# A change to a kernel

A Trainium2 kernel in Tile. Each change is traced through the code before it is run; then its result is given, and at the end why.

## The inputs

From the reference program:

~~~python
D_MODEL = 1024
BATCH = 1
SEQ = 512
DEPTH = 2
MIX_WIDTH = D_MODEL
POOL_WIDTH = MIX_WIDTH // 4
POOL_WINDOWS = (2, 4, 8, 16)
POOL_GROUPS = len(POOL_WINDOWS)
POOL_GROUP_DIM = POOL_WIDTH // POOL_GROUPS
HEAD_DIM = 64
ATTN_WIDTH = MIX_WIDTH - POOL_WIDTH
N_HEADS = ATTN_WIDTH // HEAD_DIM
DILATED_PATTERNS = ((128, 1), (512, 4), (2048, 16))
ROPE_THETA = 500000.0
ROPE_DIM = HEAD_DIM // 4
D_FF = 2816
IN_PROJ_WIDTH = POOL_WIDTH + 3 * ATTN_WIDTH
NORM_EPS = 1e-6
MASK_VALUE = -1e30
kernel_name = "hybrid_pool_dilated_attn_macaron_encoder"
_drawn_inputs = setup_inputs
def setup_inputs(seed: int = 0) -> dict:
    key = jax.random.key(seed)
    ks = jax.random.split(key, 20)
    f32 = jnp.float32
    def normal(k, shape, fan_in):
        return jax.random.normal(k, shape, f32) * (fan_in ** -0.5)
    def gain(k, shape):
        return jnp.ones(shape, f32) + 0.02 * jax.random.normal(k, shape, f32)
    x = jax.random.normal(ks[0], (BATCH, SEQ, D_MODEL), f32)
    start = jax.random.randint(ks[1], (BATCH, 1), 0, 4096, dtype=jnp.int32)
    positions = start + jnp.arange(SEQ, dtype=jnp.int32)[None, :]
    return {
        "x": x,
        "positions": positions,
        "ffn1_norm": gain(ks[2], (DEPTH, D_MODEL)),
        "ffn1_w_gate": normal(ks[3], (DEPTH, D_MODEL, D_FF), D_MODEL),
        "ffn1_w_up": normal(ks[4], (DEPTH, D_MODEL, D_FF), D_MODEL),
        "ffn1_w_down": normal(ks[5], (DEPTH, D_FF, D_MODEL), D_FF),
        "mix_norm": gain(ks[6], (DEPTH, D_MODEL)),
        "w_in": normal(ks[7], (DEPTH, D_MODEL, IN_PROJ_WIDTH), D_MODEL),
        "pool_w": normal(ks[8], (DEPTH, POOL_GROUPS, POOL_GROUP_DIM, POOL_GROUP_DIM), POOL_GROUP_DIM),
        "pool_scale": gain(ks[9], (DEPTH, POOL_WIDTH)),
        "w_out": normal(ks[10], (DEPTH, MIX_WIDTH, D_MODEL), MIX_WIDTH),
        "ffn2_norm": gain(ks[11], (DEPTH, D_MODEL)),
        "ffn2_w_gate": normal(ks[12], (DEPTH, D_MODEL, D_FF), D_MODEL),
        "ffn2_w_up": normal(ks[13], (DEPTH, D_MODEL, D_FF), D_MODEL),
        "ffn2_w_down": normal(ks[14], (DEPTH, D_FF, D_MODEL), D_FF),
        "final_norm": gain(ks[15], (D_MODEL,)),
    }
def setup_inputs(seed=0):
    import zlib
    import numpy as np
    out = dict(_drawn_inputs(seed))
    spreads = {}
    factors = {'ffn1_norm': 4.724,
     'mix_norm': 4.619,
     'pool_scale': 5.179,
     'ffn2_norm': 5.742,
     'final_norm': 2.864}
    for name, (base, spread) in spreads.items():
        noise = np.random.default_rng([zlib.crc32(name.encode()), seed]).standard_normal(out[name].shape)
        drawn = base * np.exp(spread * noise) if base else spread * noise
        out[name] = __import__('jax').numpy.asarray(drawn.astype(out[name].dtype))
    for name, factor in factors.items():
        out[name] = (out[name] * factor).astype(out[name].dtype)
    return out
~~~

## The kernel

This version passes the check below.

~~~python
import math
from contextlib import ExitStack
import numpy as np
import concourse.bass as bass
import concourse.tile as tile
from concourse import mybir
from concourse._compat import with_exitstack
F32 = mybir.dt.float32
F32R = mybir.dt.float32r
I32 = mybir.dt.int32
AF = mybir.ActivationFunctionType
ALU = mybir.AluOpType
P = 128
S = 512
D = 1024
DEPTH = 2
KD = D // P
FF = 2816
NF = FF // P
HD = 64
NH = 12
NPAIR = NH // 2
AW = NH * HD
PW = 256
EPS = 1e-6
BIG = -1.0e30
PATTERNS = ((128, 1), (512, 4), (2048, 16))
POOL_WINDOWS = (2, 4, 8, 16)
INV_FREQ = [1.0, 0.1939227432012558, 0.03760603070259094, 0.007292664609849453,
            0.0014142135623842478, 0.00027424818836152554, 5.3182957344688475e-05,
            1.0313385246263351e-05]
GW = S + 3 * P
FG = (((0, 6), (6, 11)), ((11, 17), (17, 22)))
TWO_PI = 2.0 * math.pi
C1 = 6.28125
C2 = float(np.float32(np.int32(round((TWO_PI - C1) * 2.0**21)) / 2.0**21))
C3 = TWO_PI - C1 - C2
MAGIC = 1.5 * 2.0**23
SWAP = [(i + 8 if i < 8 else i - 8 if i < 16 else i) for i in range(32)]
def shape_constants():
    p = np.arange(P)
    x = np.arange(GW)
    delta = np.abs(p[:, None] + 3 * P - x[None, :])
    count = np.zeros(delta.shape, np.int64)
    for window, dil in PATTERNS:
        count += (delta <= window // 2) & (delta % dil == 0)
    bias = np.full(delta.shape, BIG, np.float64)
    bias[count > 0] = 8.0 * np.log(count[count > 0])
    pos = np.arange(S)
    icnt = np.zeros((P, 2, S), np.float32)
    for g, w in enumerate(POOL_WINDOWS):
        lo = np.maximum(pos - w // 2, 0)
        hi = np.minimum(pos + w - 1 - w // 2, S - 1)
        icnt[(g % 2) * 64:(g % 2) * 64 + 64, g // 2, :] = 1.0 / (hi - lo + 1)
    col = np.zeros((P, 2), np.float32)
    for r in range(P):
        d = r % HD
        if d < 16:
            col[r, 0] = INV_FREQ[d % 8]
            col[r, 1] = -1.0 if d < 8 else 1.0
    return bias.astype(np.float32), icnt, col, np.eye(P, dtype=np.float32)
@with_exitstack
def trunk(ctx: ExitStack, tc: tile.TileContext, a: dict):
    nc = tc.nc
    const = ctx.enter_context(tc.tile_pool(name="const", bufs=1))
    sb = ctx.enter_context(tc.tile_pool(name="sb", bufs=1))
    psum = ctx.enter_context(tc.tile_pool(name="psum", bufs=1, space=bass.MemoryType.PSUM))
    NW, NT = 24, 28
    def t4(shape, dt, name):
        return sb.tile(shape, dt, tag="t4", name=name, bufs=NW)
    def t2(shape, dt, name):
        return sb.tile(shape, dt, tag="t2", name=name, bufs=NT)
    def t3(shape, dt, name):
        return sb.tile(shape, dt, tag="t3", name=name, bufs=8)
    def bank(tag, name):
        return psum.tile([P, S], F32, tag=tag, name=name, bufs=2)
    x = [const.tile([P, S], F32, name=f"x{c}") for c in range(KD)]
    vecs = const.tile([P, a["vecs"].shape[1]], F32, name="vecs")
    ident = const.tile([P, P], F32, name="ident")
    col = const.tile([P, 2], F32, name="col")
    gbias = const.tile([P, GW], F32, name="gbias")
    ones = const.tile([P, 1], F32, name="ones")
    npow = const.tile([P, 4], F32, name="npow")
    cosT = const.tile([P, S], F32, name="cosT")
    sinT = const.tile([P, S], F32, name="sinT")
    def gain(n, c):
        return vecs[:, n * KD + c:n * KD + c + 1]
    def pscale(l, c):
        o = (3 * DEPTH + 1) * KD + 2 * l + c
        return vecs[:, o:o + 1]
    def startup(norm):
        nc.scalar.dma_start(x[0], a["xT"][0])
        load()
        nc.gpsimd.dma_start(vecs, a["vecs"])
        for c in range(1, KD):
            (nc.scalar if c % 2 else nc.sync).dma_start(x[c], a["xT"][c])
        nc.vector.memset(ones, 1.0 / D)
        nc.vector.memset(npow, -0.5)
        norm.scaled(0)
        divide()
        flush()
        for c in range(1, KD):
            norm.scaled(c)
    def tables():
        nc.gpsimd.dma_start(ident, a["ident"])
        nc.gpsimd.dma_start(col, a["col"])
        nc.gpsimd.dma_start(gbias, a["bias"])
        pi = t2([P, S], I32, "pos_i")
        pos = a["positions"]
        nc.gpsimd.dma_start(pi, bass.AP(tensor=pos.tensor, offset=pos.offset, ap=[[0, P], [1, S]]))
        ang = t2([P, S], F32, "ang")
        k = t2([P, S], F32, "kmul")
        nc.vector.tensor_copy(ang, pi)
        nc.vector.tensor_scalar(ang, ang, col[:, 0:1], None, op0=ALU.mult)
        nc.vector.tensor_scalar(k, ang, 1.0 / TWO_PI, MAGIC, op0=ALU.mult, op1=ALU.add)
        nc.vector.tensor_scalar(k, k, MAGIC, None, op0=ALU.subtract)
        for c in (C1, C2, C3):
            nc.vector.scalar_tensor_tensor(ang, k, -c, ang, op0=ALU.mult, op1=ALU.add)
        pif = float(np.float32(3.1415925))
        nc.vector.tensor_scalar(ang, ang, pif, -pif, op0=ALU.min, op1=ALU.max)
        nc.scalar.activation(sinT, ang, AF.Sin)
        nc.scalar.activation(k, ang, AF.Sin, scale=0.5)
        nc.vector.tensor_tensor(k, k, k, op=ALU.mult)
        nc.vector.tensor_scalar(cosT, k, -2.0, 1.0, op0=ALU.mult, op1=ALU.add)
        nc.vector.tensor_scalar(sinT, sinT, col[:, 1:2], None, op0=ALU.mult)
    order = []
    for l in range(DEPTH):
        def ffn_units(i):
            gu = [(("g", i, l, f, s), a[f"gu{i}"][l, f, s], D, t4) for f in range(NF) for s in range(2)]
            dn = [[(("d", i, l, d, f0), a[f"dn{i}"][l, d, :, f0 * P:f1 * P], (f1 - f0) * P, t3)
                   for d in range(KD) for f0, f1 in part] for part in FG]
            n = NF + 2
            return gu[:n] + dn[0] + gu[n:] + dn[1]
        vu = [[(("v", l, hf, g), a["wv"][l, hf, g], 768, t4) for g in range(4)] for hf in range(2)]
        qk = [(("qk", l, p_, s), a["wqk"][l, p_, s], D, t4) for p_ in range(NPAIR) for s in range(2)]
        pu = [(("p", l, c), a["wp"][l, c], D, t4) for c in range(2)]
        wo = [(("o", l, d), a["wo"][l, d], D, t4) for d in range(KD)]
        order += ffn_units(1) + vu[0] + qk[:2] + vu[1] + pu[:1] + qk[2:] + pu[1:] + wo + ffn_units(2)
    raws, parts = [], []
    later = []
    def flush():
        todo = later[:]
        del later[:]
        for f in todo:
            f()
    AHEAD_RAW, AHEAD = 3, 2
    def load():
        key, src, n, mk = order[len(raws)]
        raw = mk([P, n], F32, f"raw{len(raws)}")
        nc.sync.dma_start(raw, src)
        raws.append(raw)
    def divide():
        i = len(parts)
        key, src, n, mk = order[i]
        hi = mk([P, n], F32R, f"whi{i}")
        nc.scalar.activation(hi, raws[i], AF.Copy)
        lo = mk([P, n], F32R, f"wlo{i}")
        raw = raws[i]
        later.append(lambda: nc.vector.tensor_tensor(lo, raw, hi.bitcast(F32), op=ALU.subtract))
        raws[i] = None
        parts.append((hi, lo))
    taken = [0]
    deferring = [False]
    def take(*key):
        i = taken[0]
        assert order[i][0] == key, (order[i][0], key)
        taken[0] += 1
        while len(parts) < min(i + AHEAD + 1, len(order)):
            while len(raws) < min(len(parts) + AHEAD_RAW, len(order)):
                load()
            divide()
            if not deferring[0]:
                flush()
        w, parts[i] = parts[i], None
        return w
    def mm3(ps, w, o, act, start, stop):
        hi, lo = w
        nc.tensor.matmul(ps, hi[:, o:o + P], act[0], start=start, stop=False)
        nc.tensor.matmul(ps, hi[:, o:o + P], act[1], start=False, stop=False)
        nc.tensor.matmul(ps, lo[:, o:o + P], act[0], start=False, stop=stop)
    def planes(t):
        return t[:, 0, :], t[:, 1, :]
    def split(dst, src, scale=None):
        hi, lo = dst
        if scale is None:
            nc.scalar.activation(hi, src, AF.Copy)
            nc.vector.tensor_tensor(lo, src, hi.bitcast(F32), op=ALU.subtract)
        else:
            nc.scalar.activation(hi, src, AF.Copy, scale=scale)
            nc.vector.scalar_tensor_tensor(lo, src, scale, hi.bitcast(F32), op0=ALU.mult, op1=ALU.subtract)
    def split_later(dst, src, then=None):
        hi, lo = dst
        nc.scalar.activation(hi, src, AF.Copy)
        def rest():
            nc.vector.tensor_tensor(lo, src, hi.bitcast(F32), op=ALU.subtract)
            if then is not None:
                then()
        later.append(rest)
    class Norm:
        def __init__(self, n, name):
            self.n, self.name, self.h, self.acc = n, name, [], None
        def scaled(self, c):
            h = planes(t4([P, 2, S], F32R, f"h_{self.name}_{c}"))
            split(h, x[c], gain(self.n, c))
            self.h.append(h)
        def chunk(self, c):
            if self.n is not None:
                self.scaled(c)
            self.square(c)
        def square(self, c):
            sq = t2([P, S], F32, f"sq_{self.name}_{c}")
            nc.scalar.activation(sq, x[c], AF.Square)
            if c == 0:
                self.acc = sq
            else:
                nc.vector.tensor_tensor(self.acc, self.acc, sq, op=ALU.add)
        def finish_col(self):
            nm = self.name
            ms = bank("D", f"ms_{nm}")
            for t in range(4):
                nc.tensor.matmul(ms[:, t:t + 1], self.acc[:, t * P:(t + 1) * P], ones,
                                 start=True, stop=True)
            r = const.tile([P, 4], F32, tag="rcol", name=f"rcol_{nm}", bufs=2)
            nc.vector.tensor_scalar(r, ms[:, 0:4], EPS, None, op0=ALU.add)
            nc.gpsimd.tensor_tensor(r, r, npow, op=ALU.pow)
            self.col = r
        def finish_row(self):
            nm = self.name
            rb = bank("D", f"rb_{nm}")
            for t in range(4):
                nc.tensor.transpose(rb[:, t * P:(t + 1) * P], self.col[:, t:t + 1].to_broadcast([P, P]), ident)
            rs = const.tile([P, S], F32, tag="rstd", name=f"rstd_{nm}", bufs=1)
            nc.vector.tensor_copy(rs, rb)
            self.row = rs
    rot = [0]
    def nextbank(name):
        t = "ABC"[rot[0] % 3]
        rot[0] += 1
        return bank(t, name)
    def ffn(which, l, norm, nxt, first=False):
        nm = f"f{which}{l}"
        acts = [None] * NF
        def gate_up(f):
            pg = nextbank(f"pg_{nm}_{f}")
            wg = take("g", which, l, f, 0)
            for k in range(KD):
                mm3(pg, wg, k * P, norm.h[k], k == 0, k == KD - 1)
            if f == 0 and first:
                for c in range(KD):
                    norm.square(c)
            if f == 0 and not first:
                norm.finish_col()
            pu = nextbank(f"pu_{nm}_{f}")
            wu = take("g", which, l, f, 1)
            for k in range(KD):
                mm3(pu, wu, k * P, norm.h[k], k == 0, k == KD - 1)
            if f == 0 and first:
                norm.finish_col()
            if f == 0:
                norm.finish_row()
            g = t2([P, S], F32, f"gs_{nm}_{f}")
            u = t2([P, S], F32, f"us_{nm}_{f}")
            nc.vector.tensor_tensor(g, pg, norm.row, op=ALU.mult)
            nc.scalar.activation(g, g, AF.Silu)
            nc.vector.tensor_tensor(u, pu, norm.row, op=ALU.mult)
            nc.vector.tensor_tensor(u, u, g, op=ALU.mult)
            act = (t2([P, S], F32R, f"ah_{nm}_{f}"), t2([P, S], F32R, f"al_{nm}_{f}"))
            split(act, u)
            acts[f] = act
        def down(d, groups):
            f_first, f_last = groups[0][0], groups[-1][1] - 1
            ps = nextbank(f"pd_{nm}_{d}_{f_first}")
            for (f0, f1) in groups:
                w = take("d", which, l, d, f0)
                for f in range(f0, f1):
                    mm3(ps, w, (f - f0) * P, acts[f], f == f_first, f == f_last)
            nc.vector.scalar_tensor_tensor(x[d], ps, 0.5, x[d], op0=ALU.mult, op1=ALU.add)
        for f in range(NF // 2 + 1):
            gate_up(f)
        for d in range(KD):
            down(d, FG[0])
        for f in range(NF // 2 + 1, NF):
            gate_up(f)
        for d in range(KD):
            down(d, FG[1])
            nxt.chunk(d)
    def mix(l, norm, nxt):
        nm = f"m{l}"
        rc = const.tile([P, S], F32, tag="rc", name=f"rc_{nm}")
        rsn = const.tile([P, S], F32, tag="rsn", name=f"rsn_{nm}")
        h = norm.h
        kk, qq, vv = {}, {}, {}
        y = [None] * KD
        yh = [None] * KD
        def values(half):
            tags = "AABB"
            ps = [bank(tags[t], f"pv_{nm}_{half}_{t}") for t in range(4)]
            for g in range(4):
                hi, lo = take("v", l, half, g)
                for t in range(4):
                    for k in (2 * g, 2 * g + 1):
                        o = (k % 2) * 384
                        for n, (p_, q_) in enumerate(((0, hi), (0, lo), (1, hi))):
                            nc.tensor.matmul(ps[t][:, :384], h[k][p_][:, t * P:(t + 1) * P], q_[:, o:o + 384],
                                             start=(k == 0 and n == 0), stop=(k == KD - 1 and n == 2))
                if g < 3:
                    yield
            if half == 0:
                norm.finish_col()
            for t in range(4):
                yield "tail"
                v = t3([P, 6, 2, HD], F32R, f"v_{nm}_{half}_{t}")
                src = ps[t][:, :384].rearrange("p (h d) -> p h d", d=HD)
                rcol = norm.col[:, t:t + 1]
                nc.scalar.activation(v[:, :, 0, :], src, AF.Copy, scale=rcol)
                nc.vector.scalar_tensor_tensor(v[:, :, 1, :], src, rcol, v[:, :, 0, :].bitcast(F32),
                                               op0=ALU.mult, op1=ALU.subtract)
                vv[half, t] = v
        def project(w, ps):
            for k in range(KD):
                mm3(ps, w, k * P, h[k], k == 0, k == KD - 1)
                if k % 2 and k < KD - 1:
                    yield
        def qk(pr, s, before=None, tag="A"):
            name = f"{'qk'[s]}_{nm}_{pr}"
            ps = bank(tag, f"pp_{name}")
            yield from project(take("qk", l, pr, s), ps)
            if before is not None:
                before()
                yield "tail"
            t = t2([P, S], F32, f"ra_{name}")
            sh = t2([P, S], F32, f"rb_{name}")
            nc.vector.tensor_tensor(t, ps, rc, op=ALU.mult)
            nc.vector.stream_shuffle(sh, ps, SWAP)
            nc.gpsimd.tensor_tensor(sh, sh, rsn, op=ALU.mult)
            nc.gpsimd.tensor_tensor(t, t, sh, op=ALU.add)
            hl = t4([P, 2, S], F32R, f"hl_{name}")
            yield "tail"
            yield
            def stacks():
                for j in range(2):
                    hd = 2 * pr + j
                    src = hl[j * HD:(j + 1) * HD].bitcast(F32)
                    if s == 0:
                        st = t4([P, 2, S], F32R, f"qq_{nm}_{hd}")
                        nc.sync.dma_start(st[0:HD].bitcast(F32), src)
                        nc.sync.dma_start(st[HD:P].bitcast(F32), src)
                        qq[hd] = st
                    else:
                        st = t2([P, S], F32R, f"kk_{nm}_{hd}")
                        nc.sync.dma_start(st[0:HD].bitcast(F32), src[:, 0, :])
                        nc.sync.dma_start(st[HD:P].bitcast(F32), src[:, 1, :])
                        kk[hd] = st
            split_later(planes(hl), t, stacks)
        den, nmx, ex, pp, po, rden = {}, {}, {}, {}, {}, {}
        def scores(hd, it):
            name = f"{nm}_{hd}"
            if it == 0:
                den[hd] = const.tile([P, 4], F32, tag="den", name=f"den_{name}", bufs=3)
                nmx[hd] = const.tile([P, 4], F32, tag="nmx", name=f"nmx_{name}", bufs=3)
                ex[hd] = []
            ps = bank("B", f"ps_{name}_{it}")
            for z in range(2):
                nc.tensor.matmul(ps, qq[hd][:, z, it * P:(it + 1) * P], kk[hd], start=(z == 0), stop=(z == 1))
            e = t2([P, S], F32, f"e_{name}_{it}")
            o = (3 - it) * P
            nc.vector.tensor_tensor_reduce(e, ps, gbias[:, o:o + S], -0.125, 3.0e38,
                                           ALU.add, ALU.min, nmx[hd][:, it:it + 1])
            nc.scalar.activation(e, e, AF.Exp, bias=nmx[hd][:, it:it + 1], scale=-1.0,
                                 accum_out=den[hd][:, it:it + 1])
            ex[hd].append(e)
        def weigh(hd, jt):
            name = f"{nm}_{hd}"
            pt = bank("C", f"pt_{name}_{jt}")
            for it in range(4):
                nc.tensor.transpose(pt[:, it * P:(it + 1) * P], ex[hd][it][:, jt * P:(jt + 1) * P], ident)
            t = (t2([P, S], F32R, f"ph_{name}_{jt}"), t2([P, S], F32R, f"pl_{name}_{jt}"))
            split_later(t, pt)
            pp[hd, jt] = t
            if jt == 3:
                pr, j = divmod(hd, 2)
                if j == 0:
                    rden[pr] = t2([P, 4, 2, HD], F32, f"rden_{nm}_{pr}")
                r = const.tile([P, 4], F32, tag="rd", name=f"rd_{name}", bufs=2)
                nc.vector.reciprocal(r, den[hd])
                nc.vector.tensor_copy(rden[pr][:, :, j, :], r.unsqueeze(2).to_broadcast([P, 4, HD]))
        def gather(hd, jt):
            if jt == 0:
                po[hd] = bank("D", f"po_{nm}_{hd}")
            v, (ph, pl) = vv[hd // 6, jt], pp.pop((hd, jt))
            wide = lambda: nc.tensor.matmul(po[hd], v[:, hd % 6].rearrange("p z d -> p (z d)"), ph,
                                            start=(jt == 0), stop=(jt == 3))
            if jt < 3:
                wide()
            nc.tensor.matmul(po[hd][0:HD], v[:, hd % 6, 0, :], pl, start=False, stop=False)
            if jt == 3:
                wide()
                combine(hd)
        def combine(hd):
            pr, j = divmod(hd, 2)
            name = f"{nm}_{hd}"
            if j == 0:
                y[2 + pr] = t2([P, S], F32, f"y_{nm}_{pr}")
            y0 = y[2 + pr]
            tl = t2([P, S], F32, f"tl_{name}")
            nc.scalar.activation(tl[0:HD], po[hd][HD:P], AF.Copy)
            later.append(lambda: nc.vector.tensor_tensor(y0[j * HD:(j + 1) * HD], po[hd][0:HD], tl[0:HD],
                                                         op=ALU.add))
        def normalise(pr):
            rd = bank("D", f"rdt_{nm}_{pr}")
            for it in range(4):
                nc.tensor.transpose(rd[:, it * P:(it + 1) * P], rden[pr][:, it].rearrange("p j d -> p (j d)"), ident)
            later.append(lambda: nc.vector.tensor_tensor(y[2 + pr], y[2 + pr], rd, op=ALU.mult))
        def prepare(c):
            yh[c] = planes(t4([P, 2, S], F32R, f"yh_{nm}_{c}"))
            split_later(yh[c], y[c])
        def pool(c, tag="A"):
            name = f"pool_{nm}_{c}"
            ps = bank(tag, f"pp_{name}")
            yield from project(take("p", l, c), ps)
            W = S + 16
            v = t4([P, W], F32, f"v_{name}")
            nc.gpsimd.memset(v[:, 0:8], 0.0)
            nc.gpsimd.memset(v[:, S + 8:W], 0.0)
            nc.vector.tensor_tensor(v[:, 8:S + 8], ps, norm.row, op=ALU.mult)
            ic = t2([P, S], F32, f"ic_{name}")
            nc.sync.dma_start(ic, a["icnt"][:, c])
            raw = t2([P, P], F32, f"pwr_{name}")
            nc.gpsimd.memset(raw, 0.0)
            for g in range(2):
                nc.sync.dma_start(raw[g * 64:(g + 1) * 64, g * 64:(g + 1) * 64], a["pool_w"][l, 2 * c + g])
            s = t4([P, W], F32, f"s_{name}")
            r = t4([P, W], F32, f"r_{name}")
            add = lambda o, i, sh, lo, n: nc.gpsimd.tensor_tensor(
                o[:, lo:lo + n], i[:, lo - sh[0]:lo - sh[0] + n], i[:, lo + sh[1]:lo + sh[1] + n], op=ALU.add)
            add(s, v, (1, 0), 1, W - 1)
            if c == 0:
                add(r, s, (1, 1), 8, S)
                first, second = s, r
            else:
                add(r, s, (1, 1), 2, W - 3)
                add(s, r, (2, 2), 4, W - 7)
                add(r, s, (4, 4), 8, S)
                first, second = s, r
            yield "tail"
            yield
            yield
            m = t2([P, S], F32, f"m_{name}")
            nc.vector.tensor_tensor(m[0:64], first[0:64, 8:S + 8], ic[0:64], op=ALU.mult)
            nc.vector.tensor_tensor(m[64:P], second[64:P, 8:S + 8], ic[64:P], op=ALU.mult)
            nc.vector.tensor_tensor(m, m, v[:, 8:S + 8], op=ALU.subtract)
            pw = (t2([P, P], F32R, f"pwh_{name}"), t2([P, P], F32R, f"pwl_{name}"))
            split_later(pw, raw)
            yield
            d = (t2([P, S], F32R, f"dh_{name}"), t2([P, S], F32R, f"dl_{name}"))
            split_later(d, m)
            yield
            yield
            po_ = bank("D", f"po_{name}")
            mm3(po_, pw, 0, d, True, True)
            yc = t2([P, S], F32, f"y_{name}")
            nc.scalar.activation(yc, po_, AF.Copy, scale=pscale(l, c))
            y[c] = yc
        wo, pso = {}, {}
        def out(d, ks):
            if d not in wo:
                wo[d] = take("o", l, d)
                pso[d] = bank("AABBC"[d], f"po_{nm}_{d}") if d < 5 else nextbank(f"po_{nm}_{d}")
            for k in ks:
                mm3(pso[d], wo[d], k * P, yh[k], k == 0, k == 7)
        def residual(d):
            nc.vector.tensor_tensor(x[d], pso[d], x[d], op=ALU.add)
            nxt.chunk(d)
        live = []
        def advance():
            said = []
            for g in list(live):
                said.append(next(g, "end"))
                if said[-1] == "end":
                    live.remove(g)
            return said
        def run(gen):
            live.append(gen)
            while True:
                flush()
                if advance()[-1] is not None:
                    break
        def scaled_tables():
            norm.finish_row()
            nc.vector.tensor_tensor(rc, cosT, norm.row, op=ALU.mult)
            nc.vector.tensor_tensor(rsn, sinT, norm.row, op=ALU.mult)
        deferring[0] = True
        run(values(0))
        run(qk(0, 0, before=scaled_tables, tag="C"))
        run(qk(0, 1, tag="C"))
        run(values(1))
        run(pool(0, tag="C"))
        run(qk(1, 0, tag="C"))
        fill = [qk(1, 1)]
        for p_ in range(2, NPAIR):
            fill += [qk(p_, 0), qk(p_, 1)]
        fill += [pool(1)]
        plan = {(9, 1): (0,), (9, 2): (2,), (9, 3): (3,), (10, 0): (4,), (10, 2): (5,), (11, 2): (1,), (12, 2): (6,)}
        work = {(10, 0): ((0, (0, 2)),), (10, 1): ((1, (0, 2)),), (10, 2): ((0, (3, 4)),), (10, 3): ((1, (3, 4)),),
                (11, 0): ((0, (5,)),), (11, 1): ((1, (5,)),), (11, 3): ((0, (1,)), (1, (1,))),
                (12, 0): ((2, (0, 2, 3)),), (12, 1): ((2, (4, 5, 1)),),
                (12, 2): ((3, (0, 2, 3)),), (12, 3): ((3, (4, 5, 1)),)}
        for s in range(NH + 1):
            if s < len(fill):
                live.append(fill[s])
            for q in range(4):
                if s < NH:
                    scores(s, q)
                flush()
                if q < 2 and s > 1:
                    gather(s - 2, q + 2)
                if q == 0 and s >= 4 and s % 2 == 0:
                    normalise((s - 4) // 2)
                for c in plan.get((s, q), ()):
                    prepare(c)
                for d, ks in work.get((s, q), ()):
                    out(d, ks)
                advance()
                if s > 0:
                    weigh(s - 1, q)
                    if q > 1:
                        gather(s - 1, q - 2)
        assert not live
        flush()
        gather(NH - 1, 2)
        out(0, (6,))
        out(1, (6,))
        gather(NH - 1, 3)
        flush()
        normalise(NPAIR - 1)
        flush()
        prepare(7)
        flush()
        out(2, (6,))
        out(3, (6,))
        out(4, (0, 2, 3, 4, 5, 1, 6))
        deferring[0] = False
        flush()
        for d in range(5):
            out(d, (7,))
            residual(d)
        for d in range(5, KD):
            out(d, (0, 2, 3, 4, 5, 1, 6, 7))
            residual(d)
    norms = [[Norm(3 * l + i, f"n{l}{i}") for i in range(3)] for l in range(DEPTH)]
    last = Norm(None, "nf")
    with tc.manual_schedule():
        startup(norms[0][0])
        tables()
        for l in range(DEPTH):
            n1, n2, n3 = norms[l]
            ffn(1, l, n1, n2, l == 0)
            mix(l, n2, n3)
            ffn(2, l, n3, norms[l + 1][0] if l + 1 < DEPTH else last)
        last.finish_col()
        last.finish_row()
        for c in range(KD):
            nc.vector.scalar_tensor_tensor(x[c], x[c], gain(3 * DEPTH, c), last.row, op0=ALU.mult, op1=ALU.mult)
            nc.sync.dma_start(a["out"][c], x[c])
def kernel(**inputs):
    import concourse.bacc as bacc
    from concourse.bass_utils import run_bass_kernel_spmd
    v = {k: np.asarray(t) for k, t in inputs.items()}
    L = DEPTH
    arrays = {}
    def tiles(w, m=P):
        l, k, n = w.shape
        return w.reshape(l, k // P, P, n // m, m).transpose(0, 3, 2, 1, 4)
    arrays["xT"] = v["x"][0].T.reshape(KD, P, S)
    arrays["positions"] = v["positions"]
    for i in (1, 2):
        g, u = tiles(v[f"ffn{i}_w_gate"]), tiles(v[f"ffn{i}_w_up"])
        arrays[f"gu{i}"] = np.stack([g, u], axis=2).reshape(L, NF, 2, P, D)
        arrays[f"dn{i}"] = tiles(v[f"ffn{i}_w_down"]).reshape(L, KD, P, FF)
    w = v["w_in"]
    arrays["wp"] = tiles(w[:, :, :PW]).reshape(L, 2, P, D)
    q = tiles(w[:, :, PW:PW + AW]).reshape(L, NPAIR, P, D)
    k = tiles(w[:, :, PW + AW:PW + 2 * AW]).reshape(L, NPAIR, P, D)
    arrays["wqk"] = np.stack([q, k], axis=2)
    wv = tiles(w[:, :, PW + 2 * AW:], 384)
    arrays["wv"] = wv.reshape(L, 2, P, 4, 2 * 384).transpose(0, 1, 3, 2, 4)
    arrays["wo"] = tiles(v["w_out"]).reshape(L, KD, P, D)
    arrays["pool_w"] = v["pool_w"]
    rows = []
    for l in range(L):
        rows += [v["ffn1_norm"][l], v["mix_norm"][l], v["ffn2_norm"][l]]
    rows.append(v["final_norm"])
    gains = np.concatenate(rows).reshape(-1, P).T
    ps = v["pool_scale"].reshape(-1, P).T
    arrays["vecs"] = np.concatenate([gains, ps], axis=1)
    arrays["bias"], arrays["icnt"], arrays["col"], arrays["ident"] = shape_constants()
    nc = bacc.Bacc("TRN2", target_bir_lowering=False, num_devices=1)
    feed, args = {}, {}
    for name, t in arrays.items():
        t = np.ascontiguousarray(t)
        feed[f"in_{name}"] = t
        args[name] = nc.dram_tensor(f"in_{name}", t.shape, mybir.dt.from_np(t.dtype), kind="ExternalInput").ap()
    args["out"] = nc.dram_tensor("out", (KD, P, S), F32, kind="ExternalOutput").ap()
    with tile.TileContext(nc) as tc:
        trunk(tc, args)
    r = run_bass_kernel_spmd(nc, [feed], core_ids=[0])
    return np.asarray(r.results[0]["out"]).reshape(D, S).T.reshape(1, S, D)
~~~

## The check

Each version is built for the chip and then run in the instruction-level simulator with its race detector on. The run must end, and the outputs must be finite and agree with the reference within bounds. A version can fail by a data race, a semaphore race, a deadlock, NaN or inf, wrong values, a read of memory that it has not written, or a refusal by the build. The simulator fills memory that was never written with NaN and refuses most reads of bytes that still belong to an earlier tile. Tile gives a tile its slot at its first write; tiles of one tag take their slots in the order in which the code first writes them, while other ready work may be reordered; a deadlock over slots is found when the kernel is built.

## Change 1, to the kernel above

~~~diff
--- before.py
+++ after.py
@@ -65,7 +65,7 @@
     const = ctx.enter_context(tc.tile_pool(name="const", bufs=1))
     sb = ctx.enter_context(tc.tile_pool(name="sb", bufs=1))
     psum = ctx.enter_context(tc.tile_pool(name="psum", bufs=1, space=bass.MemoryType.PSUM))
-    NW, NT = 24, 28
+    NW, NT, WARM = 24, 28, 10
     def t4(shape, dt, name):
         return sb.tile(shape, dt, tag="t4", name=name, bufs=NW)
     def t2(shape, dt, name):
@@ -90,24 +90,35 @@
         return vecs[:, o:o + 1]
     def startup(norm):
         nc.scalar.dma_start(x[0], a["xT"][0])
-        load()
+        load(2)
         nc.gpsimd.dma_start(vecs, a["vecs"])
-        for c in range(1, KD):
-            (nc.scalar if c % 2 else nc.sync).dma_start(x[c], a["xT"][c])
         nc.vector.memset(ones, 1.0 / D)
         nc.vector.memset(npow, -0.5)
-        norm.scaled(0)
-        divide()
-        flush()
+        idle = t2([P, S], F32, "idle")
+        nc.gpsimd.memset(idle, 0.0)
+        spark = t2([P, S], F32R, "spark")
+        nc.scalar.activation(spark, idle, AF.Copy)
         for c in range(1, KD):
+            nc.scalar.dma_start(x[c], a["xT"][c])
+        load()
+        warm = bank("D", "warm")
+        for _ in range(WARM):
+            nc.tensor.matmul(warm, spark[:, 0:P], spark, start=True, stop=True)
+        for c in range(KD):
             norm.scaled(c)
+            if c < 2:
+                divide(c)
+                flush()
+            if c == 5:
+                divide()
+                flush()
     def tables():
-        nc.gpsimd.dma_start(ident, a["ident"])
-        nc.gpsimd.dma_start(col, a["col"])
-        nc.gpsimd.dma_start(gbias, a["bias"])
+        nc.scalar.dma_start(ident, a["ident"])
+        nc.scalar.dma_start(col, a["col"])
+        nc.scalar.dma_start(gbias, a["bias"])
         pi = t2([P, S], I32, "pos_i")
         pos = a["positions"]
-        nc.gpsimd.dma_start(pi, bass.AP(tensor=pos.tensor, offset=pos.offset, ap=[[0, P], [1, S]]))
+        nc.scalar.dma_start(pi, bass.AP(tensor=pos.tensor, offset=pos.offset, ap=[[0, P], [1, S]]))
         ang = t2([P, S], F32, "ang")
         k = t2([P, S], F32, "kmul")
         nc.vector.tensor_copy(ang, pi)
@@ -144,21 +155,29 @@
         for f in todo:
             f()
     AHEAD_RAW, AHEAD = 3, 2
-    def load():
+    def load(pieces=1):
         key, src, n, mk = order[len(raws)]
         raw = mk([P, n], F32, f"raw{len(raws)}")
-        nc.sync.dma_start(raw, src)
+        for z in range(pieces):
+            o, e = z * n // pieces, (z + 1) * n // pieces
+            nc.sync.dma_start(raw[:, o:e], src[:, o:e])
         raws.append(raw)
-    def divide():
-        i = len(parts)
+    def divide(half=None):
+        i = len(parts) - 1 if half == 1 else len(parts)
         key, src, n, mk = order[i]
-        hi = mk([P, n], F32R, f"whi{i}")
-        nc.scalar.activation(hi, raws[i], AF.Copy)
-        lo = mk([P, n], F32R, f"wlo{i}")
+        if half == 1:
+            hi, lo = parts[i]
+        else:
+            hi = mk([P, n], F32R, f"whi{i}")
+            lo = mk([P, n], F32R, f"wlo{i}")
+            parts.append((hi, lo))
+        o, e = (0, n) if half is None else (half * n // 2, (half + 1) * n // 2)
         raw = raws[i]
-        later.append(lambda: nc.vector.tensor_tensor(lo, raw, hi.bitcast(F32), op=ALU.subtract))
-        raws[i] = None
-        parts.append((hi, lo))
+        nc.scalar.activation(hi[:, o:e], raw[:, o:e], AF.Copy)
+        later.append(lambda: nc.vector.tensor_tensor(lo[:, o:e], raw[:, o:e], hi[:, o:e].bitcast(F32),
+                                                     op=ALU.subtract))
+        if half != 0:
+            raws[i] = None
     taken = [0]
     deferring = [False]
     def take(*key):
@@ -198,11 +217,12 @@
         later.append(rest)
     class Norm:
         def __init__(self, n, name):
-            self.n, self.name, self.h, self.acc = n, name, [], None
+            self.n, self.name, self.h, self.acc = n, name, [None] * KD, None
+            self.order = list(range(KD))
         def scaled(self, c):
             h = planes(t4([P, 2, S], F32R, f"h_{self.name}_{c}"))
             split(h, x[c], gain(self.n, c))
-            self.h.append(h)
+            self.h[c] = h
         def chunk(self, c):
             if self.n is not None:
                 self.scaled(c)
@@ -210,7 +230,7 @@
         def square(self, c):
             sq = t2([P, S], F32, f"sq_{self.name}_{c}")
             nc.scalar.activation(sq, x[c], AF.Square)
-            if c == 0:
+            if self.acc is None:
                 self.acc = sq
             else:
                 nc.vector.tensor_tensor(self.acc, self.acc, sq, op=ALU.add)
@@ -240,24 +260,14 @@
     def ffn(which, l, norm, nxt, first=False):
         nm = f"f{which}{l}"
         acts = [None] * NF
-        def gate_up(f):
-            pg = nextbank(f"pg_{nm}_{f}")
-            wg = take("g", which, l, f, 0)
-            for k in range(KD):
-                mm3(pg, wg, k * P, norm.h[k], k == 0, k == KD - 1)
-            if f == 0 and first:
-                for c in range(KD):
-                    norm.square(c)
-            if f == 0 and not first:
-                norm.finish_col()
-            pu = nextbank(f"pu_{nm}_{f}")
-            wu = take("g", which, l, f, 1)
-            for k in range(KD):
-                mm3(pu, wu, k * P, norm.h[k], k == 0, k == KD - 1)
-            if f == 0 and first:
-                norm.finish_col()
-            if f == 0:
-                norm.finish_row()
+        def product(f, s):
+            ps = nextbank(f"p{'gu'[s]}_{nm}_{f}")
+            w = take("g", which, l, f, s)
+            ks = norm.order if f == 0 else range(KD)
+            for n, k in enumerate(ks):
+                mm3(ps, w, k * P, norm.h[k], n == 0, n == KD - 1)
+            return ps
+        def activate(f, pg, pu):
             g = t2([P, S], F32, f"gs_{nm}_{f}")
             u = t2([P, S], F32, f"us_{nm}_{f}")
             nc.vector.tensor_tensor(g, pg, norm.row, op=ALU.mult)
@@ -267,6 +277,23 @@
             act = (t2([P, S], F32R, f"ah_{nm}_{f}"), t2([P, S], F32R, f"al_{nm}_{f}"))
             split(act, u)
             acts[f] = act
+        def gate_up(f):
+            activate(f, product(f, 0), product(f, 1))
+        def gate_up_first():
+            pg0 = product(0, 0)
+            if first:
+                for c in range(KD):
+                    norm.square(c)
+            else:
+                norm.finish_col()
+            pu0 = product(0, 1)
+            if first:
+                norm.finish_col()
+                tables()
+            pg1 = product(1, 0)
+            norm.finish_row()
+            activate(0, pg0, pu0)
+            activate(1, pg1, product(1, 1))
         def down(d, groups):
             f_first, f_last = groups[0][0], groups[-1][1] - 1
             ps = nextbank(f"pd_{nm}_{d}_{f_first}")
@@ -275,7 +302,8 @@
                 for f in range(f0, f1):
                     mm3(ps, w, (f - f0) * P, acts[f], f == f_first, f == f_last)
             nc.vector.scalar_tensor_tensor(x[d], ps, 0.5, x[d], op0=ALU.mult, op1=ALU.add)
-        for f in range(NF // 2 + 1):
+        gate_up_first()
+        for f in range(2, NF // 2 + 1):
             gate_up(f)
         for d in range(KD):
             down(d, FG[0])
@@ -445,6 +473,7 @@
             yield "tail"
             yield
             yield
+            yield
             m = t2([P, S], F32, f"m_{name}")
             nc.vector.tensor_tensor(m[0:64], first[0:64, 8:S + 8], ic[0:64], op=ALU.mult)
             nc.vector.tensor_tensor(m[64:P], second[64:P, 8:S + 8], ic[64:P], op=ALU.mult)
@@ -500,10 +529,10 @@
         for p_ in range(2, NPAIR):
             fill += [qk(p_, 0), qk(p_, 1)]
         fill += [pool(1)]
-        plan = {(9, 1): (0,), (9, 2): (2,), (9, 3): (3,), (10, 0): (4,), (10, 2): (5,), (11, 2): (1,), (12, 2): (6,)}
+        plan = {(9, 1): (0,), (9, 2): (2,), (9, 3): (3,), (10, 0): (4,), (10, 2): (5,), (12, 0): (1,), (12, 2): (6,)}
         work = {(10, 0): ((0, (0, 2)),), (10, 1): ((1, (0, 2)),), (10, 2): ((0, (3, 4)),), (10, 3): ((1, (3, 4)),),
-                (11, 0): ((0, (5,)),), (11, 1): ((1, (5,)),), (11, 3): ((0, (1,)), (1, (1,))),
-                (12, 0): ((2, (0, 2, 3)),), (12, 1): ((2, (4, 5, 1)),),
+                (11, 1): ((0, (5,)),), (11, 3): ((1, (5,)),),
+                (12, 0): ((2, (0, 2, 3)),), (12, 1): ((2, (4, 5)), (0, (1,))),
                 (12, 2): ((3, (0, 2, 3)),), (12, 3): ((3, (4, 5, 1)),)}
         for s in range(NH + 1):
             if s < len(fill):
@@ -529,39 +558,56 @@
         flush()
         gather(NH - 1, 2)
         out(0, (6,))
-        out(1, (6,))
+        out(1, (1, 6))
         gather(NH - 1, 3)
         flush()
         normalise(NPAIR - 1)
         flush()
         prepare(7)
         flush()
-        out(2, (6,))
+        out(2, (1, 6))
         out(3, (6,))
         out(4, (0, 2, 3, 4, 5, 1, 6))
         deferring[0] = False
         flush()
-        for d in range(5):
-            out(d, (7,))
+        nxt.order = [0, 5, 1, 6, 2, 7, 3, 4]
+        for d in nxt.order:
+            out(d, (7,) if d < 5 else (0, 2, 3, 4, 5, 1, 6, 7))
             residual(d)
-        for d in range(5, KD):
-            out(d, (0, 2, 3, 4, 5, 1, 6, 7))
-            residual(d)
+    def finale(norm):
+        tok = [bank("ABCD"[i // 2], f"tok{i}") for i in range(6)]
+        gx = [None] * KD
+        def turn(c):
+            for t in range(3):
+                nc.tensor.transpose(tok[2 * t + c // 4][:, c % 4 * P:(c % 4 + 1) * P], gx[c][:, t * P:(t + 1) * P], ident)
+        for c in range(KD):
+            gx[c] = t2([P, S], F32, f"gx{c}")
+            nc.scalar.activation(gx[c], x[c], AF.Copy, scale=gain(3 * DEPTH, c))
+            turn(c)
+        norm.finish_col()
+        tok += [bank("ABCD"[i // 2], f"tok{i}") for i in range(6, 8)]
+        for c in range(KD):
+            nc.tensor.transpose(tok[6 + c // 4][:, c % 4 * P:(c % 4 + 1) * P], gx[c][:, 3 * P:], ident)
+        for i in range(8):
+            t, e = divmod(i, 2)
+            o = t2([P, S], F32, f"o{i}")
+            scale = norm.col[:, t:t + 1]
+            if e == 0:
+                nc.scalar.activation(o, tok[i], AF.Copy, scale=scale)
+                nc.scalar.dma_start(a["out"][t, :, :S], o)
+            else:
+                nc.vector.tensor_scalar(o, tok[i], scale, None, op0=ALU.mult)
+                nc.sync.dma_start(a["out"][t, :, S:], o)
     norms = [[Norm(3 * l + i, f"n{l}{i}") for i in range(3)] for l in range(DEPTH)]
     last = Norm(None, "nf")
     with tc.manual_schedule():
         startup(norms[0][0])
-        tables()
         for l in range(DEPTH):
             n1, n2, n3 = norms[l]
             ffn(1, l, n1, n2, l == 0)
             mix(l, n2, n3)
             ffn(2, l, n3, norms[l + 1][0] if l + 1 < DEPTH else last)
-        last.finish_col()
-        last.finish_row()
-        for c in range(KD):
-            nc.vector.scalar_tensor_tensor(x[c], x[c], gain(3 * DEPTH, c), last.row, op0=ALU.mult, op1=ALU.mult)
-            nc.sync.dma_start(a["out"][c], x[c])
+        finale(last)
 def kernel(**inputs):
     import concourse.bacc as bacc
     from concourse.bass_utils import run_bass_kernel_spmd
@@ -600,8 +646,8 @@
         t = np.ascontiguousarray(t)
         feed[f"in_{name}"] = t
         args[name] = nc.dram_tensor(f"in_{name}", t.shape, mybir.dt.from_np(t.dtype), kind="ExternalInput").ap()
-    args["out"] = nc.dram_tensor("out", (KD, P, S), F32, kind="ExternalOutput").ap()
+    args["out"] = nc.dram_tensor("out", (S // P, P, D), F32, kind="ExternalOutput").ap()
     with tile.TileContext(nc) as tc:
         trunk(tc, args)
     r = run_bass_kernel_spmd(nc, [feed], core_ids=[0])
-    return np.asarray(r.results[0]["out"]).reshape(D, S).T.reshape(1, S, D)
+    return np.asarray(r.results[0]["out"]).reshape(1, S, D)
~~~

### Trace

1. The diff hunk by hunk:
 - `NW, NT, WARM`: a new constant, 10.
 - `startup`: new t2 tiles `idle` and `spark`, a D bank `warm`, raw0 loaded in two pieces, and halved `divide(c)`.
 - `tables`: DMAs move to `nc.scalar`, and the call moves into the first FFN.
 - `load`/`divide`: column pieces.
 - `Norm`: `h` becomes a list of 8 entries, with an `order`, and `acc` is tested by None.
 - `ffn`: `product`, `activate` and `gate_up_first` hold three PSUM banks at once.
 - `pool`: one more yield.
 - `plan`/`work`: chunk 1 moves later.
 - Tail of `mix`: d is now visited as 0, 5, 1, 6, 2, 7, 3, 4 (tags A, B, C).
 - `finale`: transposes into 8 banks, with output shape (4, 128, 1024).

2. Startup. Is `spark` written before PE reads it? `nc.gpsimd.memset(idle, 0.0)` writes all 512 columns and `nc.scalar.activation(spark, idle, AF.Copy)` writes all of spark. The 10 matmuls each start and stop in one D bank that nobody reads, so its release follows the last matmul.

3. Halved divide. At c=0, `i = len(parts)` = 0; hi and lo are created, columns 0:512 are written, and raws[0] stays. At c=1, `i = len(parts) - 1` = 0; columns 512:1024 are written, then raws[0] becomes None. The lambda holds `raw` itself. At c=5 `divide()` takes i=1, and raws[1] was loaded by the second `load()`. The first `take` then finds two parts and loads up to five raws. Every byte of whi0 and wlo0 is written.

4. Tables moved. Who reads `ident`, `cosT` and `sinT` first? `finish_row` uses ident after `product(1, 0)`, and `tables()` stands before that. cosT is read in `mix`. `finish_col` needs only acc, ones and npow, all set earlier.

5. `gate_up_first`. pg0, pu0 and pg1 take A, B, C; the fourth product takes A's second slot, after activate(0) is issued. D carries ms and rb. No tag needs more than two slots, and the old pd tiles are freed by their DVE reads.

6. Pool timing. `fill` has 1+8+1 = 10 entries, so pool(1) enters at s=9. Its advances are: (9,0..2) projection yields, (9,3) tail, (10,0..2) three yields, (10,3) m and pw, (11,0) d, (11,1) a yield, (11,2) po_ and y[1]. `(12, 0): (1,)` prepares it afterwards, and yh[1].lo is flushed at the start of (12,1), before `(0, (1,))`. At (11,2), po[9] has been combined by that trip's flush, and po_ fits in D beside it.

7. Coverage of k:
 - d=0: 0,2 / 3,4 / 5 / 1 / 6 / 7.
 - d=1: 0,2 / 3,4 / 5 / 1,6 / 7.
 - d=2: 0,2,3 / 4,5 / 1,6 / 7.
 - d=3: 0,2,3 / 4,5,1 / 6 / 7.
 - d=4: all, then 7.
 Each k occurs once, beginning at 0 and ending at 7, so start and stop are right.

8. `take("o", l, d)` keys. d=0..4 were taken already; the new loop takes 5, 6, 7 in that order, so the assert holds. `nxt.order` equals the order in which h is written, and all eight entries of h are filled.

9. t4 at take o5. Live: yh 8, wo1-4 8, o5 and o6 4, raws 2, h_0 1, making 23. The load makes 24, so whi7 must await a slot. Does anything free one? `out(5)` on PE needs neither whi7 nor wlo7 and frees wo5, so ACT and DVE resume.

10. PSUM in the tail: which tag does each late d receive? `nextbank` calls per FFN: 4 for f=0,1, then 20*2=40, then 16 downs, making 60. `"ABC"[rot[0] % 3]` with rot=60 gives d=5 A, d=6 B, d=7 C. For layer 1, rot=60+3+60+60=183, again 0 modulo 3.

11. Occupants. `bank("AABBC"[d], ...)` puts pso0 and pso1 in A, pso2 and pso3 in B, pso4 in C, with bufs=2. The loop by hand:
 - d=0 finishes and residual(0) frees an A slot.
 - d=5 takes that A slot, and residual(5) frees it.
 - d=1 finishes and frees the other A slot.
 - d=6 asks for B. pso2 still lacks `out(2, (7,))` and its residual; pso3 likewise. Both B slots are held.

12. Is any B tile released earlier? The score banks are older than pso2 and pso3, and these two are read only by `residual(2)` and `residual(3)`, at positions 5 and 7 of the order. The first matmul of pso6 therefore waits for `out(2, (7,))`, which stands behind it on PE. The Trainium skill has MATMULs start and complete in program order, so the queue cannot step over it. DVE also has residual(6) ahead of residual(2). The removed code finished d=0..4 before asking for banks 5 to 7, so it had no such cycle.

13. Could reordering at build save it? `out(2, (7,))` itself is ready, so a scheduler free to move it ahead of out(6), and residual(2) ahead of residual(6) on DVE, would break the cycle. The code stands under `with tc.manual_schedule()`, whose body is not printed. Its name and the hand-placed `later`/`flush` point to code order per engine.

14. `finale`. tok0-5 hold A, B, C, two each; ms_nf takes D and is released by the read into `rcol`; tok6 and tok7 then take both D slots. `gx` has all columns written before the transposes. Token tile t scaled by `norm.col[:, t:t+1]` suits [token, feature], and the halves `:S` and `S:` fill the output.

15. Weighing: the data paths, coverage and indices hold. The one fault is the B bank asked for by d=6 while pso2 and pso3 are open, in both layers. With code order kept, the build should find a slot cycle between PE's pso6 matmul and the later `out(2, (7,))`. The remaining doubt is whether ready work may overtake under the manual schedule. The expectation is a deadlock.

Verdict before the run: it deadlocks (chance of passing: 17 in 100).

### Result

The version deadlocked.

~~~text
DeadlockException: Deadlock detected!
Tile po_m0_6_4762 (needed by I-4763, InstMatmult from kernel.py::197) is waiting for a slot of tag 'B' of pool 'psum' (bufs=2); all of that tag's slots are held by po_m0_2_4537, po_m0_3_4590.
Tile whi106_4758 (needed by I-4760, InstActivation from kernel.py::176) is waiting for a slot of tag 't4' of pool 'sb' (bufs=24); all of that tag's slots are held by h_n02_0_4703, h_n02_1_4750, h_n02_5_4740, raw106_4671, raw107_4708, raw108_4756, whi100_4312, whi101_4347, whi102_4534, whi104_4673, whi105_4710, wlo100_4313, wlo101_4348, wlo102_4535, wlo104_4674, wlo105_4711, yh_m0_0_4193, yh_m0_1_4530, yh_m0_2_4226, yh_m0_3_4253, yh_m0_4_4308, yh_m0_5_4374, yh_m0_6_4583, yh_m0_7_4659.
If the tiles on a line above must be live at the same time, raise bufs= for their tag or give some of them another tag.
  line 650, in kernel: with tile.TileContext(nc) as tc:
~~~

## Trying a fix

Steps 11 and 12 already found this: `po_m0_6_4762` waits for tag 'B' (bufs=2), held by `po_m0_2_4537` and `po_m0_3_4590`, whose closing matmuls stand later on PE. The `whi106_4758` line follows from it, since only out(6) frees whi104 and wlo104. Position 2 must precede 6.

~~~diff
--- before.py
+++ after.py
@@ -571,5 +571,5 @@
         deferring[0] = False
         flush()
-        nxt.order = [0, 5, 1, 6, 2, 7, 3, 4]
+        nxt.order = [0, 5, 2, 6, 1, 7, 3, 4]
         for d in nxt.order:
             out(d, (7,) if d < 5 else (0, 2, 3, 4, 5, 1, 6, 7))
~~~

residual(0) frees an A bank for d=5, residual(2) a B bank for d=6, and d=7 takes the C slot beside pso4. The t4 count touches 24 at takes 5, 6 and 7, but each time the out of that d frees its own two weight tiles without needing the waiting one. After out(7) seven yh tiles go. Both layers repeat this. The remaining risk is in the unreached second FFN and `finale`; it looks small. Chance of passing: 86 in 100.

The patched version passed the check.

The pass confirms that finishing position 2 ahead of 6 breaks the cycle and that tag 't4' needed no change, in both layers. The patch cures the fault for the check; the patched version was not run on a chip. It only swaps the places of d=1 and d=2 in the order. "Position 2 must precede 6" is too strong: finishing 3 first, or another tag for d=6, would also free it from the wait. No hunk was tested alone.

## Why change 1 failed

The deciding rule is that, once all slots of a tag are held, a new tile of that tag needs a holder whose remaining uses do not wait, by an engine's order or by data, for the new tile's first write; it rests on the code's `bufs=2` and on the build's refusal. The removed loop closed d=0 to 4 before it asked for banks for d=5 to 7, and so protected the unchanged line in `out` that mixes fixed and rotating tags.

On a chip. The build stops while the instructions are being ordered, so no program exists and nothing reaches a chip.

The trace in hindsight. The verdict was right, and steps 10 to 12 decided it. Step 9's count holds for the take of o5, but the step stopped there and did not follow `take("o", l, 6)`, where the message's second waiting tile arises.

Step 13 rested partly on a guess, since the body of `manual_schedule` is not printed. The result settles that `out(2, (7,))` was not moved ahead of the blocked matmul. "In both layers" in step 15 agrees with 183 modulo 3, but the message shows only layer 0; the pass of the patched version covers both layers without showing that layer 1 would have failed.

To carry over. When uses of tiles that share slots are reordered, list which tag each new tile takes, rotating ones included, and, where all of that tag's slots are held, check that the remaining uses of one holder can run without the new tile's first write.
